# A change to a kernel

A Trainium2 kernel in Tile. Each change is traced through the code before it is run; then its result is given, and at the end why.

## The inputs

From the reference program:

~~~python
D_MODEL = 1024
BATCH = 1
SEQ = 512
DEPTH = 2
GRID_W = 64
CTX_LEN = 256
N_BRANCH = 4
BRANCH_W = 512
HY_CH = 512
HY_ORDER = 2
HY_BANDS = 16
HY_EMB = 1 + 2 * HY_BANDS
HY_FFN = 64
HY_MIN_DECAY = 3.07
HY_MAX_DECAY = 15.35
GA_HEADS = 4
GA_KV = 2
GA_HD = 128
ML_HEADS = 4
ML_HD = 128
ML_CHUNK = 64
ML_GATES = 2 * 2 * ML_HEADS
WA_HEADS = 8
WA_KV = 2
WA_HD = 64
WINDOW = 128
Q_BLOCK = 128
ROPE_BASE = 10000.0
D_FF = 4 * D_MODEL
EPS = 1e-6
NEG_INF = -1e30
HY_COLS = 3 * HY_CH
GA_COLS = (GA_HEADS + 2 * GA_KV) * GA_HD
ML_COLS = 4 * ML_HEADS * ML_HD + ML_GATES
WA_COLS = (WA_HEADS + 2 * WA_KV) * WA_HD
GATE_COLS = N_BRANCH * D_MODEL
N_IN = HY_COLS + GA_COLS + ML_COLS + WA_COLS + GATE_COLS
kernel_name = "hybrid_parallel_gated_diffusion_block"
_first_inputs = setup_inputs
_narrow_inputs = setup_inputs
~~~

The reference program's inputs, by name, type and shape:

~~~text
x: float32 [1, 512, 1024]
c: float32 [1, 1024]
ctx: float32 [1, 256, 1024]
c_ctx: float32 [1024]
w_mod: float32 [2, 1024, 6144]
b_mod: float32 [2, 6144]
ln1_g: float32 [2, 1024]
ln2_g: float32 [2, 1024]
w_in: float32 [2, 1024, 9488]
hy_conv_w: float32 [2, 3, 1536]
hy_conv_b: float32 [2, 1536]
hy_pe_w1: float32 [2, 33, 64]
hy_pe_b1: float32 [2, 64]
hy_freq: float32 [2, 2, 64]
hy_pe_w2: float32 [2, 64, 64]
hy_pe_b2: float32 [2, 64]
hy_pe_w3: float32 [2, 64, 2048]
hy_decay: float32 [2, 2048]
hy_skip: float32 [2, 2, 512]
ga_q_g: float32 [2, 128]
ga_k_g: float32 [2, 128]
ml_conv_w: float32 [2, 3, 1024]
ml_conv_b: float32 [2, 1024]
ml_gate_b: float32 [2, 16]
ml_norm_g: float32 [2, 512]
wa_sink: float32 [2, 8]
w_up: float32 [2, 4, 512, 1024]
w_out: float32 [2, 1024, 1024]
mlp_w1: float32 [2, 1024, 4096]
mlp_b1: float32 [2, 4096]
mlp_w2: float32 [2, 4096, 1024]
mlp_b2: float32 [2, 1024]
final_g: float32 [1024]
~~~

## The kernel

This version passes the check below. Parts that the changes do not touch are left out, as marked.

~~~python
import itertools
import math
from collections import deque
from contextlib import ExitStack
import numpy as np
import concourse.bass as bass
import concourse.tile as tile
from concourse import mybir
from concourse._compat import with_exitstack
F32 = mybir.dt.float32
F32R = mybir.dt.float32r
I32 = mybir.dt.int32
AF = mybir.ActivationFunctionType
ALU = mybir.AluOpType
AX = mybir.AxisListType
PSUM = bass.MemoryType.PSUM
DRAM = bass.MemoryType.DRAM
P = 128
D = 1024
KD = D // P
SEQ = 512
CTX = 256
TOT = SEQ + CTX
DEPTH = 2
EPS = 1e-6
NEG = -1e30
HY0, GA0, ML0, WA0, GT0 = 0, 1536, 2560, 4624, 5392
LAT = (0, SEQ)
CTXS = (SEQ, CTX)
NT, NS = 17, 8
LEAD = 7.0
MAGIC = 12582912.0
class Unit:
    def __init__(self, lab, body, pre=None, kind=None, end=False, after=0.0):
        self.lab, self.body, self.pre, self.kind, self.end, self.after = lab, body, pre, kind, end, after
        self.loaded = False
VROWS = [
# ... lines 38 to 41 left out
def host_constants():
# ... lines 43 to 52 left out
    pos = np.arange(SEQ)
# ... lines 54 to 64 left out
    for n in (SEQ, CTX):
        N = 2 * n
        bins = np.concatenate([np.arange(n // 2), n - 1 - np.arange(n // 2)])
        tt = np.arange(n // 2)
# ... lines 69 to 88 left out
def hybrid_block(ctx: ExitStack, tc: tile.TileContext, I, C, out, dbg=None, stop=None):
    nc = tc.nc
    dbg = dbg or {}
    cp = ctx.enter_context(tc.tile_pool(name="const", bufs=1))
    hp = ctx.enter_context(tc.tile_pool(name="hpool", bufs=1))
    rp = ctx.enter_context(tc.tile_pool(name="raw", bufs=4))
    wp = ctx.enter_context(tc.tile_pool(name="wsplit", bufs=6))
    sp = ctx.enter_context(tc.tile_pool(name="slots", bufs=1))
    tp = ctx.enter_context(tc.tile_pool(name="tiny", bufs=18))
    pp = ctx.enter_context(tc.tile_pool(name="psum", bufs=1, space=PSUM))
    dp = ctx.enter_context(tc.tile_pool(name="scratch", bufs=1, space=DRAM))
    cnt, ph, clk, last, busy = [0], ["pre"], [0.0], [None], [False]
    def uid(s):
        cnt[0] += 1
        return f"{ph[0]}__{s}_{cnt[0]}"
    def slot(dt=F32, name="s"):
        return sp.tile([P, TOT], dt, tag="t", name=uid(name), bufs=NT)
    def big(dt=F32, name="s"):
        return sp.tile([P, 1024], dt, tag="s", name=uid(name), bufs=NS)
    def tiny(w, name="t"):
        return tp.tile([P, w], F32, tag=f"t{w}", name=uid(name))
    def p2():
        return pp.tile([P, 1024], F32, tag="p2", name=uid("p2"), bufs=2)
    def p1():
        return pp.tile([P, 512], F32, tag="p1", name=uid("p1"), bufs=2)
    def pf1():
        return pp.tile([P, 512], F32, tag="m", name=uid("m"), bufs=2)
    def yslot():
        return sp.tile([P, TOT], F32R, tag="y", name=uid("y"), bufs=8)
    def fslot(name):
        return sp.tile([P, TOT], F32, tag="y", name=uid(name), bufs=8)
    def gslot():
        return sp.tile([P, TOT], F32, tag="g", name=uid("g"), bufs=4)
    def acc_tile(segs, filler=False):
        if filler:
            return [(t0, n, pf1()[:, :n]) for t0, n in segs]
        w, t = span(segs), p2()
        return [(w.start, w.stop - w.start, t[:, w])]
    def dram(shape, name):
        return dp.tile(shape, F32, tag=name, name=name)
    def dump(name, ap, dst=None):
        if name in dbg:
            nc.sync.dma_start(dbg[name] if dst is None else dst(dbg[name]), ap)
    def const(name, shape, src=None, dt=F32, eng=None):
        t = cp.tile(shape, dt, tag=name, name=name)
        if src is not None:
            (eng or nc.sync).dma_start(t, src)
        return t
    def ts(o, i, a, b, op0, op1=None, eng=None):
        if op1 is None:
            (eng or nc.vector).tensor_scalar(o, i, a, None, op0)
        else:
            (eng or nc.vector).tensor_scalar(o, i, a, b, op0, op1)
    def tt(o, a, b, op, eng=None):
        (eng or nc.vector).tensor_tensor(o, a, b, op)
    def stt(o, a, s, b, op0, op1):
        nc.vector.scalar_tensor_tensor(o, a, s, b, op0, op1)
    def act(o, i, f, bias=0.0, scale=1.0, accum=None):
        if accum is None:
            nc.scalar.activation(o, i, f, bias=bias, scale=scale)
        else:
            nc.scalar.activation(o, i, f, bias=bias, scale=scale, accum_out=accum)
    def low(H, L, src, heng=None, leng=None):
        if heng is nc.vector:
            nc.vector.tensor_copy(H, src)
        else:
            nc.scalar.copy(H, src)
        tt(L, src, H.bitcast(F32), ALU.subtract, eng=leng)
    def in_order(ins, cost):
        if last[0] is not None:
            tc.add_manual_dep(ins.ins, last[0].ins.name, mybir.DependencyInfo(
                mybir.DependencyClass.NoSync, mybir.DependencyReason.DATA), reason="order")
        last[0] = ins
        clk[0] += cost
    def mm(ps, a, b, start, stop_, pos=None):
        n = int(np.prod(ps.shape[1:]))
        if a.dtype == F32R:
            cost = n * (0.43e-3 if n >= 256 else 1.7e-3)
        else:
            cost = max(n * 1.7e-3, 0.214) if n > 2 else 0.47
        if pos is None:
            in_order(nc.tensor.matmul(ps, lhsT=a, rhs=b, start=start, stop=stop_), cost)
        else:
            in_order(nc.tensor.matmul(ps, lhsT=a, rhs=b, start=start, stop=stop_, tile_position=pos),
                     cost * ps.shape[0] / P)
    def mm3(ps, a, b, start, stop_):
        mm(ps, a[0], b[0], start, False)
        mm(ps, a[0], b[1], False, False)
        mm(ps, a[1], b[0], False, stop_)
    def tr(o, i):
        n = i.partition_size() if hasattr(i, "partition_size") else i.shape[0]
        in_order(nc.tensor.transpose(o, i, ident[:n, :n]), 0.109)
# ... lines 181 to 199 left out
    spec = {}
    for l, n in ((0, SEQ), (0, CTX), (1, SEQ)):
        spec[l, n] = dram([2, 4, n // P, 2, P, P], f"spec{l}_{n}")
# ... lines 203 to 207 left out
    def load_vectors(l):
        vt = cp.tile([P, 256], F32, tag=f"vec{l}", name=f"vec{l}")
        raw = [slot(name="vraw"), slot(name="vraw")]
        nc.vector.memset(raw[1][:, :P], 0.0)
        for nm, k in VROWS:
            b = vbase[nm]
            if nm.endswith("_gs"):
                src = I[nm[:-1]][l].rearrange("(h x f) -> h x f", h=2, x=2)
                for h in range(2):
                    for x in range(2):
                        d0 = h * 64 + (1 - x) * 32
                        nc.sync.dma_start(raw[b // P][b % P : b % P + 1, d0 : d0 + 32], src[h, x : x + 1, :])
                continue
            src = I[nm][l]
            if len(src.shape) == 2:
                src = src.rearrange("a (r c) -> (a r) c", c=P)
            else:
                src = src.rearrange("(r c) -> r c", c=P)
            o = 0
            while o < k:
                m = min(k - o, P - (b + o) % P)
                nc.sync.dma_start(raw[(b + o) // P][(b + o) % P : (b + o) % P + m, :P], src[o : o + m, :])
                o += m
        ps = p1()
        for j in range(2):
            tr(ps[:, j * P : (j + 1) * P], raw[j][:, :P])
        nc.vector.tensor_copy(vt, ps[:, :256])
        return vt
    def vcol(vt, nm, i=0):
        b = vbase[nm] + i
        return vt[:, b : b + 1]
    def rawtile():
        return rp.tile([P, 512], F32, tag="raw", name=uid("raw"))
    def whalf():
        return [wp.tile([P, 512], F32R, tag=f"w{x}", name=uid(f"w{x}")).rearrange("p (k n) -> p k n", k=4) for x in "HL"]
    def load(src):
        raw = rawtile().rearrange("p (k n) -> p k n", k=4)
        if callable(src):
            src(raw)
        else:
            nc.sync.dma_start(raw, src.rearrange("(k p) n -> p k n", p=P))
        H, L = whalf()
        low(H, L, raw, leng=nc.gpsimd)
        return H, L
    def wcols(src, x):
        return src[512 * x : 512 * x + 512]
    def proj(ps, halves, mov):
        last_ = len(halves) - 1
        for x, half in enumerate(halves):
            if half is None:
                continue
            H, L = half
# ... lines 260 to 266 left out
    def now(g):
        for lat in g:
            clk[0] += lat or 0.0
    def span(segs):
        a = min(s[0] for s in segs)
        b = max(s[0] + s[1] for s in segs)
        return slice(a, b)
    def rsqrt_cols(o, src, n, scale=1.0):
        a, y, t = tiny(8, "ra"), tiny(8, "ry"), tiny(8, "rt")
        A, Y, T = a[:, :n], y[:, :n], t[:, :n]
        ts(A, src, scale, EPS, ALU.mult, ALU.add)
        ts(Y.bitcast(I32), A.bitcast(I32), -0.5, float(0x5F3759DF), ALU.mult, ALU.add)
        ts(A, A, -0.5, None, ALU.mult)
        for i in range(3):
            tt(T, Y, Y, ALU.mult)
            tt(T, T, A, ALU.mult)
            stt(o if i == 2 else Y, T, 1.5, Y, ALU.add, ALU.mult)
    def bcast_cols(ps, cols, n):
        for j in range(n):
            mm(ps[:, j * P : (j + 1) * P], cols[:, j : j + 1].to_broadcast([P, P]), ident, True, True)
# ... lines 287 to 292 left out
    scp = const("scp", [P, KD, 32])
    nc.vector.memset(scp, 0.0)
    nc.vector.tensor_copy(scp[:, :, 0:2], pcc[:, 0:16].rearrange("p (v k) -> p k v", v=2))
    modT = [const(f"modT{l}", [P, 48, 2]) for l in range(DEPTH)]
    def mod_block(l, vt, j):
        S = {}
        def pre(b, x):
            def f():
                S[b, x] = rawtile().rearrange("p (k n) -> p k n", k=4)
                c0 = j * 512 + b * P
                nc.sync.dma_start(S[b, x], I["w_mod"][l][512 * x : 512 * x + 512, c0 : c0 + P].rearrange("(k p) n -> p k n", p=P))
            return f
        def body(b, x):
            if (b, x) == (0, 0):
                S["ps"] = pf1()
            ps, rv = S["ps"], S.pop((b, x))
            for g in range(4):
                mm(ps[32 * g : 32 * g + 32, b * P : (b + 1) * P], scp[:, 4 * x + g, :], rv[:, g, :],
                   x == 0, x == 1, pos=(0, 32 * g))
            if (b, x) == (3, 1):
                S["ev"] = gslot()
                nc.scalar.copy(S["ev"][:, :512], ps)
            yield 0.0
        def finish():
            pm = pf1()
            for b in range(4):
                mm(pm[:, b * 64 : (b + 1) * 64], S["ev"][:, b * P : (b + 1) * P], sel, True, True)
            bb = vbase["b_mod"] + 4 * j
            tt(modT[l][:, 4 * j : 4 * j + 4, :], pm[:, :256].rearrange("p (b n) -> p b n", b=4)[:, :, 0:2],
               vt[:, bb : bb + 4].unsqueeze(2).to_broadcast([P, 4, 2]), ALU.add)
            yield 0.0
        lab = f"mod{l}"
        us = [Unit(lab, body(b, x), pre(b, x), "r", end=(b, x) == (3, 1)) for b in range(4) for x in range(2)]
        return us, Unit(lab, finish(), end=True)
    def mod_scale(l, vt, which, gname):
        t = cp.tile([P, KD, 2], F32, tag=f"msc{l}{which}", name=f"msc{l}_{which}")
        g = vt[:, vbase[gname] : vbase[gname] + KD].unsqueeze(2).to_broadcast([P, KD, 2])
        stt(t, modT[l][:, which * 8 : which * 8 + 8, :], 1.0, g, ALU.add, ALU.mult)
        return t
    def rms_stat(xs, segs):
        w = span(segs)
        a = slot(name="ssq")
        for k in range(KD):
            if k == 0:
                act(a[:, w], xs[0][:, w], AF.Square)
# ... lines 338 to 343 left out
        ps = p1()
# ... lines 345 to 352 left out
    def norm_mod(xs, segs, sc, sh, hH, hL):
        pb = yield from rms_stat(xs, segs)
        w = span(segs)
        for k in range(KD):
            t, f = slot(name="nt"), slot(name="nf")
            tt(t[:, w], xs[k][:, w], pb[:, w], ALU.mult)
            for i, (t0, n) in enumerate(segs):
                v = 0 if t0 == 0 else 1
                q = slice(t0, t0 + n)
                act(hH[:, k, q], t[:, q], AF.Identity, bias=sh[:, k, v : v + 1], scale=sc[:, k, v : v + 1])
                ts(f[:, q], t[:, q], sc[:, k, v : v + 1], sh[:, k, v : v + 1], ALU.mult, ALU.add)
            tt(hL[:, k, w], f[:, w], hH[:, k, w].bitcast(F32), ALU.subtract)
        yield 4.0
    def conv3(u, ps, w0, w1, w2, b):
        cuts = []
        for t0, n, ap in ps:
            cuts += [(t0, n, ap)] if n <= 512 else [(t0, 512, ap[:, :512]), (t0 + 512, n - 512, ap[:, 512:])]
        for t0, n, ap in cuts:
            e = t0 + n
            act(u[:, t0:e], ap, AF.Identity, bias=b, scale=w1)
            stt(u[:, t0 + 1 : e], ap[:, : n - 1], w0, u[:, t0 + 1 : e], ALU.mult, ALU.add)
            stt(u[:, t0 : e - 1], ap[:, 1:], w2, u[:, t0 : e - 1], ALU.mult, ALU.add)
    rs_t = {}
    def sine(o, src, b, fr, n):
        a, r = fslot(name="sa"), fslot(name="sr")
        A, R = a[0:64, :n], r[0:64, :n]
        ts(A, src, b, fr, ALU.add, ALU.mult)
        ts(R, A, 1.0 / (2 * math.pi), MAGIC, ALU.mult, ALU.add)
        ts(R, R, MAGIC, None, ALU.subtract)
        c1 = 6.28125
        c2 = float(np.float32(2 * math.pi - c1))
        stt(A, R, -c1, A, ALU.mult, ALU.add)
        stt(A, R, -c2, A, ALU.mult, ALU.add)
        ts(A, A, 3.1415925, -3.1415925, ALU.min, ALU.max)
        act(o, A, AF.Sin)
    def filter_spectrum(l, n):
        kt, nb = n // P, n // 256
        zt, mw = fslot(name="zt"), fslot(name="mw")
        nc.sync.dma_start(zt[0:33, :n], C[f"zt{n}"])
        nc.sync.dma_start(mw[0:33, 0:64], I["hy_pe_w1"][l])
        nc.sync.dma_start(mw[0:64, 64:128], I["hy_pe_w2"][l])
        cols = tiny(8, "fcol")
        for j, src in enumerate((I["hy_pe_b1"][l], I["hy_pe_b2"][l], I["hy_freq"][l, 0], I["hy_freq"][l, 1])):
            nc.sync.dma_start(cols[0:64, j : j + 1], src.rearrange("(p o) -> p o", o=1))
        ps = pf1()
        mm(ps[0:64, :n], mw[0:33, 0:64], zt[0:33, :n], True, True)
        h1 = fslot(name="h1")
        sine(h1[0:64, :n], ps[0:64, :n], cols[0:64, 0:1], cols[0:64, 2:3], n)
        yield 6.0
        ps = pf1()
        mm(ps[0:64, :n], mw[0:64, 64:128], h1[0:64, :n], True, True)
        h2 = fslot(name="h2")
        sine(h2[0:64, :n], ps[0:64, :n], cols[0:64, 1:2], cols[0:64, 3:4], n)
        yield 6.0
        tabs = []
        for nm in ("fc", "fs"):
            t = big(name=nm)
            tv = t[:, : kt * n // 2].rearrange("p (k n) -> p k n", k=kt)
            nc.sync.dma_start(tv, C[f"{nm}{n}"].rearrange("(k p) n -> p k n", p=P))
            tabs.append(tv)
        rs = const(f"rs{l}_{n}", [P, 8])
        rs_t[l, n] = rs
        sd = spec[l, n]
        for o in range(2):
            for hf in range(2):
                dec, w3 = fslot(name="dec"), fslot(name="w3")
                for d in range(2):
                    c0 = (o * 2 + d) * 512 + hf * 256
# ... lines 421 to 426 left out
                for k in range(kt):
                    pf = pf1()
                    mm(pf, h2[0:64, k * P : (k + 1) * P], w3[0:64, :512], True, True)
                    env, f = fslot(name="env"), fslot(name="filt")
                    act(env[:, :512], dec[:, :512], AF.Exp, scale=ntn[n][:, k : k + 1])
                    tt(f[:, :512], pf, env[:, :512], ALU.mult)
# ... lines 433 to 435 left out
                    else:
                        act(env[:, :512], f[:, :512], AF.Square)
                        tt(acc[:, :512], acc[:, :512], env[:, :512], ALU.add, eng=nc.gpsimd)
                    ab = abs_[k // 2][:, (k % 2) * 512 : (k % 2) * 512 + 512]
                    tt(ab[:, 0:256], f[:, 0:256], f[:, 256:512], ALU.add, eng=nc.gpsimd)
                    tt(ab[:, 256:512], f[:, 0:256], f[:, 256:512], ALU.subtract, eng=nc.gpsimd)
                    yield 1.0
                yield 3.0
                tt(acc[:, 0:256], acc[:, 0:256], acc[:, 256:512], ALU.add)
                pc = pf1()
                for c in range(2):
                    mm(pc[:, c : c + 1], acc[:, c * P : (c + 1) * P], ones, True, True)
                r0 = o * 4 + hf * 2
                rsqrt_cols(rs[:, r0 : r0 + 2], pc[:, 0:2], 2)
                for ri in range(2):
                    for b in range(nb):
                        pe = pf1()
                        for par in range(2):
                            ks = range(par * kt // 2, (par + 1) * kt // 2)
                            for k in ks:
                                mm(pe[:, par * 256 : par * 256 + 256], tabs[ri][:, k, b * P : (b + 1) * P],
                                   abs_[k // 2][:, (k % 2) * 512 + ri * 256 : (k % 2) * 512 + ri * 256 + 256], k == ks[0], k == ks[-1])
                        od, kk = fslot(name="od"), fslot(name="kk")
                        nc.scalar.copy(od[:, :256], pe[:, 256:512])
                        tt(kk[:, 0:256], pe[:, 0:256], od[:, :256], ALU.add)
                        tt(kk[:, 256:512], pe[:, 0:256], od[:, :256], ALU.subtract)
                        for m in range(2):
                            nc.sync.dma_start(sd[o, hf * 2 : hf * 2 + 2, m * nb + b, ri, :, :].rearrange("c p n -> p c n"),
                                              kk[:, m * 256 : m * 256 + 256].rearrange("p (c n) -> p c n", c=2))
                        yield 0.5
    def hview(hH, hL):
        return lambda k: (hH[:, k, :], hL[:, k, :])
    def intake(l, specs, mov):
        def weights(col, segs, permute, use):
            w = I["w_in"][l][:, col : col + P]
            return [load((lambda raw, x=x: permute(raw, x)) if permute else wcols(w, x)) for x in range(2)]
        while busy[0]:
            yield 0.4
        busy[0] = True
        ahead = weights(*specs[0])
        yield LEAD
        for i, (col, segs, permute, use) in enumerate(specs):
            W = ahead
            if i + 1 < len(specs):
                ahead = weights(*specs[i + 1])
            ps = acc_tile(segs)
            yield from proj(ps, W, mov)
            use(ps)
        busy[0] = False
    def evac(dst, ps, f=None):
        for t0, n, ap in ps:
            (f or nc.scalar.copy)(dst[:, t0 : t0 + n], ap)
    def tokens_major(v, segs):
        dst = p2()
        for t0, n in segs:
            for j in range(t0 // P, (t0 + n) // P):
                tr(dst[:, j * P : (j + 1) * P], v[:, j * P : (j + 1) * P])
        return dst
    def window_branch(l, vt, mov, segs, ymk):
# ... lines 495 to 501 left out
        def rope(ps, sg):
# ... lines 503 to 512 left out
            H, L = slot(F32R, "wqH"), slot(F32R, "wqL")
# ... lines 514 to 517 left out
        K, Q, Y, PY = {}, {}, {}, {}
        def query(j):
            def perm(raw, x):
                for r in range(2):
                    c0 = WA0 + (j + 4 * r) * 64
                    nc.sync.dma_start(raw[:, :, r * 64 : r * 64 + 64],
                                      wcols(I["w_in"][l][:, c0 : c0 + 64], x).rearrange("(k p) n -> p k n", p=P))
            def use(ps):
                Q[j] = rope(ps, segs)
            return 0, segs, perm, use
        def use_k(ps):
            K[0] = rope(ps, full)
# ... lines 530 to 532 left out
        V = slot(name="wV")
# ... lines 534 to 536 left out
        def step(j, i, r):
# ... lines 538 to 583 left out
                    PT = slot(name="wpt")
# ... lines 585 to 607 left out
    def global_branch(l, vt, mov, segs, ymk):
# ... lines 609 to 619 left out
        def take(ps):
            s, sq = slot(name="gr"), slot(name="gsq")
            evac(s, ps)
            evac(sq, ps, lambda d, a: act(d, a, AF.Square))
            return s, sq
        def prep(s, sq, sg, nm, normed):
# ... lines 626 to 653 left out
            H, L = slot(F32R, "gqH"), slot(F32R, "gqL")
# ... lines 655 to 657 left out
        K, Q, Y = {}, {}, {}
        def key(kv):
            def use_k(ps):
                K[kv] = take(ps)
            def use_v(ps):
                V = slot(name="vT")
                evac(V, ps)
                K[kv] += (V,)
            return [(GA0 + 512 + kv * P, full, None, use_k), (GA0 + 768 + kv * P, full, None, use_v)]
        def query(h):
            def use(ps):
                Q[h] = take(ps)
            return GA0 + h * P, segs, None, use
        def rows(kv, h):
            yield from intake(l, (key(kv) if kv is not None else []) + [query(h)], mov)
            if kv is not None:
                s, sq, v = K[kv]
                pt = tokens_major(v, full)
                V = slot(name="gV")
                nc.vector.tensor_copy(V[:, :TOT], pt[:, :TOT])
                kH, kL, _ = yield from prep(s, sq, full, "ga_k_g", True)
                K[kv] = kH, kL, V
            else:
                yield 2.0
            Q[h] = yield from prep(*Q[h], segs, "ga_q_g", False)
        def step(h, i):
# ... lines 684 to 704 left out
            PT = big(name="gpt")
# ... lines 706 to 725 left out
    def mlstm_branch(l, vt, mov, segs, ymk):
# ... lines 727 to 730 left out
        raw = rawtile()
        nc.sync.dma_start(raw[:, :128].rearrange("p (k n) -> p k n", k=KD),
                          I["w_in"][l][:, ML0 + 2048 : ML0 + 2064].rearrange("(k p) n -> p k n", p=P))
        W = []
        for x in range(2):
            H, L = (t.rearrange("p k n -> p (k n)") for t in whalf())
# ... lines 737 to 748 left out
        G = slot(name="mG")
        evac(G, pg, lambda d, a: ts(d, a, gb[:, 0:1], None, ALU.add))
        ab, e = slot(name="mab"), slot(name="me")
# ... lines 752 to 762 left out
        B, A, M = slot(name="mB"), slot(name="mA"), slot(name="mM")
# ... lines 764 to 783 left out
        R = big(name="mR")
# ... lines 785 to 794 left out
        for x, (src, dst, js) in enumerate(((A, colA, range(6)), (E2, colE, range(6)), (Sx, colS, range(4, 6)))):
# ... lines 796 to 804 left out
        def silu_conv(ps, ci, sg):
            u, o = slot(name="mu"), slot(name="mq")
            conv3(u, ps, vcol(vt, "ml_conv_w", ci), vcol(vt, "ml_conv_w", 8 + ci),
                  vcol(vt, "ml_conv_w", 16 + ci), vcol(vt, "ml_conv_b", ci))
            q = span(sg)
            th = slot(name="mth")
            act(th[:, q], u[:, q], AF.Tanh, scale=0.5)
            stt(o[:, q], th[:, q], 1.0, u[:, q], ALU.add, ALU.mult)
            return o
# ... lines 814 to 816 left out
        S = {}
        def head(h):
            T = {}
            def use(nm, f):
                def g(ps):
                    T[nm] = f(ps)
                return g
            def take_v(ps):
                v = slot(name="vT")
                evac(v, ps)
                return v
# ... lines 828 to 833 left out
            V = big(name="mV")
# ... lines 835 to 838 left out
        def mix(h):
# ... lines 840 to 859 left out
            for d in range(2):
                cidx = 32 * d + h
                MB, MD = big(name="MB"), slot(name="MD")
# ... lines 863 to 962 left out
    def hyena_branch(l, vt, mov, segs, ymk):
# ... lines 964 to 981 left out
        U = {}
        def inputs(ct):
            U[ct] = [slot(name="hu") for _ in range(3)]
            def spec_(g):
                ci = g * 4 + ct
                return (HY0 + ci * P, segs, None,
                        lambda ps: conv3(U[ct][g], ps, vcol(vt, "hy_conv_w", ci), vcol(vt, "hy_conv_w", 12 + ci),
                                         vcol(vt, "hy_conv_w", 24 + ci), vcol(vt, "hy_conv_b", ci)))
            yield from intake(l, [spec_(g) for g in range(3)], mov)
        def conv(ct, o, t0, n):
# ... lines 992 to 1010 left out
            X = big(name="X")
# ... lines 1012 to 1042 left out
        def mix(ct):
            for o in range(2):
                yield from pipe([conv(ct, o, t0, n) for t0, n in segs])
                yield 5.0
            ymk(ct)(None, U[ct][0], nc.gpsimd)
# ... lines 1048 to 1051 left out
    def ymaker(l, n, segs):
        yd = dram([4, 2, P, TOT], f"yd{l}_{n}")
        w = span(segs)
        def mk(j):
            H, L = slot(F32R, "yH"), slot(F32R, "yL")
            def put(seg=None, src=None, leng=None):
                if src is not None:
                    q = w if seg is None else slice(seg[0], seg[0] + seg[1])
                    src = src[:, w] if seg is None else src[:, : seg[1]]
                    low(H[:, q], L[:, q], src, leng=leng)
                if seg is None:
                    for x, t in enumerate((H, L)):
                        nc.sync.dma_start(yd[j, x][:, w], t[:, w].bitcast(F32))
                    dump(f"y{'abcd'[n]}{l}", H[:, w].bitcast(F32), lambda d: d[j][:, w])
            return put
        return yd, mk
    def gate_units(l, n, m, mov, segs, put, after=0.0):
        W, T = {}, {}
        src = I["w_in"][l][:, GT0 + n * D + m * P : GT0 + n * D + (m + 1) * P]
        def pre(x):
            def f():
                W[x] = load(wcols(src, x))
            return f
        def body(x):
            if x == 0:
                T["ps"] = acc_tile(segs, True)
            yield from proj(T["ps"], [None] * x + [W.pop(x)] + [None] * (1 - x), mov)
            if x:
                put(T["ps"])
        return [Unit(f"gt{l}", body(x), pre(x), "w", end=x == 1, after=after) for x in range(2)]
    def pipe(gens, depth=2):
        it, live, more = iter(gens), [], True
        while True:
            while more and len(live) < depth:
# ... lines 1086 to 1088 left out
                else:
                    live.append([g, clk[0]])
            if not live:
                return
            e = next((e for e in live if e[1] <= clk[0] + 1e-6), None)
            if e is None:
                yield min(e[1] for e in live) - clk[0]
                continue
            try:
                e[1] = next(e[0]) + clk[0]
            except StopIteration:
                live.remove(e)
            yield 0.0
    jobs, side = deque(), deque()
    cur = [None, 0.0, False]
    def prefetch():
        n = {"w": 0, "r": 0}
        if cur[0] is not None and cur[0].kind:
            n[cur[0].kind] += 1
        for u in itertools.islice(jobs, 12):
            if u.pre is None:
                continue
            if not u.loaded:
                if n[u.kind] >= 2 or u.after > clk[0] + 1e-6:
                    return
                ph[0] = u.lab
                u.pre()
                u.loaded, u.after = True, clk[0] + LEAD
            n[u.kind] += 1
    def next_fill():
        if cur[0] is not None:
            return cur[1]
        t = jobs[0].after if jobs else 1e9
        if side and not cur[2]:
            t = min(t, side[0].after)
        return t
    def fill_step():
        mine, t = ph[0], clk[0] + 1e-6
        if cur[0] is None:
            if side and not cur[2] and side[0].after <= t:
                q = side
            else:
                prefetch()
                ph[0] = mine
                if not jobs or jobs[0].after > t:
                    return False
                q = jobs
            cur[0], cur[1] = q.popleft(), 0.0
            if q is jobs:
                cur[2] = not cur[0].end
                prefetch()
        if cur[1] > t:
            ph[0] = mine
            return False
        ph[0] = cur[0].lab
        try:
            cur[1] = next(cur[0].body) + clk[0]
        except StopIteration:
            cur[0] = None
        ph[0] = mine
        return True
    def run(lab, gen, pace=0):
        ready, i = clk[0], 0
        while True:
            if ready <= clk[0] + 1e-6:
                ph[0] = lab
                try:
                    ready = next(gen) + clk[0]
                except StopIteration:
                    return
                i += 1
                if pace and i % pace == 0:
                    fill_step()
            elif not fill_step():
                clk[0] = min(ready, max(next_fill(), clk[0] + 0.05))
    def drain(q=None):
        while cur[0] is not None or jobs or side:
            if not fill_step():
                clk[0] = max(next_fill(), clk[0] + 0.05)
    def side_steps(lab, g):
        def one(u):
            lat = next(g, None)
            if lat is not None:
                side.appendleft(Unit(lab, None, end=True, after=clk[0] + lat))
                side[0].body = one(side[0])
            yield 0.0
        u = Unit(lab, None, end=True)
        u.body = one(u)
        side.append(u)
    def up_weights(l, n, m):
        src = I["w_up"][l, n][:, m * P : (m + 1) * P]
        def perm(raw):
            for r in range(2):
                nc.sync.dma_start(raw[64 * r : 64 * r + 64],
                                  src[256 * r : 256 * r + 256, :].rearrange("(k p) n -> p k n", p=64))
        return load(perm if n == 3 else src)
    def y_load(yd, w, tile_):
        ys = []
        for j in range(4):
            t = [tile_() for _ in range(2)]
            for x in range(2):
                nc.sync.dma_start(t[x][:, w].bitcast(F32), yd[j, x][:, w])
            ys.append(t)
        return ys
    def merge_units(l, n, mov, segs, yd, gd=None, first=False):
        w = span(segs)
        T = {}
        after = clk[0] + 6.0
        def tanh_to(m):
            def put(ps):
                T["g", m] = gslot()
                evac(T["g", m], ps, lambda d, a: act(d, a, AF.Tanh, scale=0.5))
            return put
        def pre(m):
            def f():
                if m == 0:
                    T["y"] = y_load(yd, w, yslot)
                T["w", m] = up_weights(l, n, m)
                if gd is not None:
                    sg = gslot()
                    nc.sync.dma_start(sg[:, w], gd[m][:, w])
                    act(sg[:, w], sg[:, w], AF.Tanh, scale=0.5)
                    T["g", m] = sg
                if not first:
                    T["a", m] = gslot()
                    nc.sync.dma_start(T["a", m][:, w], accd[m][:, w])
            return f
        def body(m):
            pu = acc_tile(segs, True)
            yield from proj(pu, [T.pop(("w", m))], lambda k: T["y"][k])
            sg = T.pop(("g", m))
            for t0, c, ap in pu:
                stt(sg[:, t0 : t0 + c], sg[:, t0 : t0 + c], 1.0, ap, ALU.add, ALU.mult)
            if not first:
                ac = T.pop(("a", m))
                tt(ac[:, w], sg[:, w], ac[:, w], ALU.add, eng=nc.gpsimd)
                sg = ac
            nc.sync.dma_start(accd[m][:, w], sg[:, w])
        us = []
        for m in range(KD):
            if gd is None:
                us += gate_units(l, n, m, mov, segs, tanh_to(m), after)
            us.append(Unit(f"mg{n}x{l}", body(m), pre(m), "w", end=True, after=after))
        return us
    def last_merge(l, n, gd, segs, yd, out_):
        w = span(segs)
        ys = y_load(yd, w, lambda: slot(F32R, "y0"))
        for m in range(KD):
# ... lines 1237 to 1245 left out
            H, L = yslot(), big(F32R, "mL")
            low(H[:, w], L[:, w], ac[:, w])
            out_.append((H, L))
    def residual(x, ps, g, k):
        for t0, n, ap in ps:
            for a, b, v in ((0, SEQ, 0), (SEQ, TOT, 1)):
                a, b = max(a, t0), min(b, t0 + n)
                if a < b:
                    stt(x[:, a:b], ap[:, a - t0 : b - t0], g[:, k, v : v + 1], x[:, a:b], ALU.mult, ALU.add)
    def out_proj(l, mov, segs):
        xs = []
        w = span(segs)
        for k in range(KD):
            x = slot(name="x")
            nc.sync.dma_start(x[:, w], xd[k][:, w])
            W = [load(wcols(I["w_out"][l][:, k * P : (k + 1) * P], h)) for h in range(2)]
            ps = acc_tile(segs)
            now(proj(ps, W, lambda i: mov[i]))
            residual(x, ps, modT[l][:, 16:24, :], k)
            xs.append(x)
        return xs
    def mlp(l, vt, xs, mov, segs):
        w = span(segs)
        g2 = modT[l][:, 40:48, :]
        gb = const(f"g2b{l}", [P, 16])
        gbv = gb.rearrange("p (k v) -> p k v", v=2)
        tt(gbv, g2, vt[:, vbase["mlp_b2"] : vbase["mlp_b2"] + KD].unsqueeze(2).to_broadcast([P, KD, 2]), ALU.mult)
        for k in range(KD):
            for t0, n in segs:
                v = 0 if t0 == 0 else 1
                q = slice(t0, t0 + n)
                ts(xs[k][:, q], xs[k][:, q], gbv[:, k, v : v + 1], None, ALU.add, eng=None)
        def up(c):
            a = []
            for j in range(4):
                f = c * 4 + j
                ps = acc_tile(segs)
                W = [load(wcols(I["mlp_w1"][l][:, f * P : (f + 1) * P], h)) for h in range(2)]
                yield from proj(ps, W, mov)
                r, q = slot(name="mr"), slot(name="mq")
                evac(r, ps, lambda d, a: act(d, a, AF.Relu, bias=vcol(vt, "mlp_b1", f)))
                tt(q[:, w], r[:, w], r[:, w], ALU.mult, eng=nc.gpsimd)
                H, L = yslot(), big(F32R, "aL")
                low(H[:, w], L[:, w], q[:, w])
                a.append((H, L))
            return a
        def down(c, a):
            for m in range(KD):
                ps = acc_tile(segs)
                W = load(I["mlp_w2"][l][c * 512 : (c + 1) * 512, m * P : (m + 1) * P])
                yield from proj(ps, [W], lambda k: a[k])
                residual(xs[m], ps, g2, m)
        prev = None
        for c in range(8):
            a = yield from up(c)
            if prev is not None:
                yield from down(c - 1, prev)
            prev = a
        yield from down(7, prev)
    full = [LAT, CTXS]
    vts = {}
    vts[0] = load_vectors(0)
    xs = []
    toks = []
    for j in range(6):
        t = big(name="xin")
        src = I["x"][0][j * P : (j + 1) * P, :] if j < 4 else I["ctx"][0][(j - 4) * P : (j - 3) * P, :]
        nc.sync.dma_start(t, src)
        toks.append(t)
    for k in range(KD):
        ps = p2()
        for j in range(6):
            tr(ps[:, j * P : (j + 1) * P], toks[j][:, k * P : (k + 1) * P])
        x = slot(name="x")
        nc.scalar.copy(x[:, :TOT], ps[:, :TOT])
        xs.append(x)
    def spill(xs, w):
        for k in range(KD):
            nc.sync.dma_start(xd[k][:, w], xs[k][:, w])
    def first_mod(us):
        loads = [u for u in us if u.pre]
        for u in loads[:2]:
            u.pre()
        yield LEAD
        i = 2
        for u in us:
            yield from u.body
            if u.pre:
                if i < len(loads):
                    loads[i].pre()
                    i += 1
                yield 0.8
    def mod_units(l, js):
        blocks = [mod_block(l, vts[l], j) for j in js]
        us = list(blocks[0][0])
        for a, b in zip(blocks, blocks[1:] + [None]):
            if b is not None:
                us += b[0]
            us.append(a[1])
        return us
    side_steps("spec0", itertools.chain(filter_spectrum(0, SEQ), filter_spectrum(0, CTX)))
    run("mod0", first_mod(mod_units(0, range(4))))
    for l in range(DEPTH):
        segs = full if l < DEPTH - 1 else [LAT]
        w = span(segs)
        vt = vts[l]
        if l:
            side_steps(f"spec{l}", filter_spectrum(l, SEQ))
        sc1 = mod_scale(l, vt, 1, "ln1_g")
        hH = hp.tile([P, KD, TOT], F32R, tag="hH", name=uid("hH"))
        hL = hp.tile([P, KD, TOT], F32R, tag="hL", name=uid("hL"))
        run(f"norm{l}", norm_mod(xs, full, sc1, modT[l][:, 0:8, :], hH, hL))
        spill(xs, span(segs))
        mov = hview(hH, hL)
        for k in range(KD):
            if f"h{l}" in dbg:
                dump(f"h{l}", hH[:, k, :].bitcast(F32), lambda d, k=k: d[k])
        gd = {n: dram([KD, P, TOT], f"gate{l}_{n}") for n in (2, 0)}
        def store_to(n, m):
            def put(ps):
                sg = gslot()
                evac(sg, ps)
                nc.sync.dma_start(gd[n][m][:, w], sg[:, w])
            return put
        blocks, done = [mod_block(l, vt, j) for j in range(4, 12)], None
        for i, (n, m) in enumerate((n, m) for n in (2, 0) for m in range(KD)):
            jobs.extend(gate_units(l, n, m, mov, segs, store_to(n, m)))
            if done is not None:
                jobs.append(done)
                done = None
            if i % 2 == 0:
                jobs.extend(blocks[i // 2][0])
                done = blocks[i // 2][1]
        yds = {}
        for n, lab, branch in ((3, "wa", window_branch), (1, "ga", global_branch), (2, "ml", mlstm_branch),
                               (0, "hy", hyena_branch)):
            yds[n], mk = ymaker(l, n, segs)
            run(f"{lab}{l}", branch(l, vt, mov, segs, mk))
            if n:
                jobs.extend(merge_units(l, n, mov, segs, yds[n], gd.get(n), first=n == 3))
            while n == 1 and side:
                if not fill_step():
                    clk[0] = max(next_fill(), clk[0] + 0.05)
        drain()
        sc2 = mod_scale(l, vt, 4, "ln2_g")
        res = []
        run(f"mg0x{l}", last_merge(l, 0, gd[0], segs, yds[0], res))
        ts(modT[l][:, 16:24, :], modT[l][:, 16:24, :], 0.5, None, ALU.mult)
        ph[0] = f"out{l}"
        xs = out_proj(l, res, segs)
        for k in range(KD):
            dump(f"xm{l}", xs[k][:, w], lambda d, k=k: d[k][:, w])
        hH = hp.tile([P, KD, TOT], F32R, tag="hH", name=uid("hH"))
        hL = hp.tile([P, KD, TOT], F32R, tag="hL", name=uid("hL"))
        run(f"nrm2x{l}", norm_mod(xs, segs, sc2, modT[l][:, 24:32, :], hH, hL))
        if l + 1 < DEPTH:
            vts[l + 1] = load_vectors(l + 1)
            jobs.extend(mod_units(l + 1, range(4)))
        run(f"mlp{l}", mlp(l, vt, xs, hview(hH, hL), segs), pace=5)
        drain()
        for k in range(KD):
            dump(f"xo{l}", xs[k][:, w], lambda d, k=k: d[k][:, w])
    ph[0] = "fin"
    fg = slot(name="fg")
    nc.sync.dma_start(fg[0:8, :P], I["final_g"].rearrange("(k p) -> k p", p=P))
    pf = p1()
    tr(pf[:, 0:8], fg[0:8, :P])
    fgc = tiny(8, "fgc")
    nc.vector.tensor_copy(fgc, pf[:, 0:8])
    got = {}
    def stat():
        got["pb"] = yield from rms_stat(xs, [LAT])
# ... lines 1418 to 1422 left out
        ps = p2()
# ... lines 1424 to 1431 left out
_INS = ["x", "c", "ctx", "c_ctx", "w_mod", "b_mod", "ln1_g", "ln2_g", "w_in", "hy_conv_w", "hy_conv_b",
# ... lines 1433 to 1435 left out
def kernel(**inputs):
# ... lines 1437 to 1440 left out
    def add(dst, name, key, a):
        a = np.ascontiguousarray(a)
        arrays[key] = a
        dst[name] = nc.dram_tensor(key, a.shape, mybir.dt.from_np(a.dtype), kind="ExternalInput").ap()
# ... lines 1445 to 1448 left out
    out = nc.dram_tensor("out_0_dram", (1, SEQ, D), F32, kind="ExternalOutput").ap()
# ... lines 1450 to 1454 left out
~~~

## The check

Each version is built for the chip and then run in the instruction-level simulator with its race detector on. The run must end, and the outputs must be finite and agree with the reference within bounds. A version can fail by a data race, a semaphore race, a deadlock, NaN or inf, wrong values, a read of memory that it has not written, or a refusal by the build. The simulator fills memory that was never written with NaN and refuses most reads of bytes that still belong to an earlier tile. Tile gives a tile its slot at its first write; tiles of one tag take their slots in the order in which the code first writes them, while other ready work may be reordered; a deadlock over slots is found when the kernel is built.

## Change 1, to the kernel above

~~~diff
--- before.py
+++ after.py
@@ -303,15 +303,15 @@
                 nc.sync.dma_start(S[b, x], I["w_mod"][l][512 * x : 512 * x + 512, c0 : c0 + P].rearrange("(k p) n -> p k n", p=P))
             return f
         def body(b, x):
-            if (b, x) == (0, 0):
+            if x == 0:
                 S["ps"] = pf1()
+                if b == 0:
+                    S["ev"] = gslot()
             ps, rv = S["ps"], S.pop((b, x))
             for g in range(4):
-                mm(ps[32 * g : 32 * g + 32, b * P : (b + 1) * P], scp[:, 4 * x + g, :], rv[:, g, :],
-                   x == 0, x == 1, pos=(0, 32 * g))
-            if (b, x) == (3, 1):
-                S["ev"] = gslot()
-                nc.scalar.copy(S["ev"][:, :512], ps)
+                mm(ps[32 * g : 32 * g + 32, 0:P], scp[:, 4 * x + g, :], rv[:, g, :], x == 0, x == 1, pos=(0, 32 * g))
+            if x:
+                nc.scalar.copy(S["ev"][:, b * P : (b + 1) * P], ps[:, 0:P])
             yield 0.0
         def finish():
             pm = pf1()
@@ -322,7 +322,7 @@
                vt[:, bb : bb + 4].unsqueeze(2).to_broadcast([P, 4, 2]), ALU.add)
             yield 0.0
         lab = f"mod{l}"
-        us = [Unit(lab, body(b, x), pre(b, x), "r", end=(b, x) == (3, 1)) for b in range(4) for x in range(2)]
+        us = [Unit(lab, body(b, x), pre(b, x), "r", end=x == 1) for b in range(4) for x in range(2)]
         return us, Unit(lab, finish(), end=True)
     def mod_scale(l, vt, which, gname):
         t = cp.tile([P, KD, 2], F32, tag=f"msc{l}{which}", name=f"msc{l}_{which}")
@@ -385,25 +385,30 @@
         stt(A, R, -c2, A, ALU.mult, ALU.add)
         ts(A, A, 3.1415925, -3.1415925, ALU.min, ALU.max)
         act(o, A, AF.Sin)
+    def filter_hidden(l, ns):
+        for n in ns:
+            zt, mw = fslot(name="zt"), fslot(name="mw")
+            nc.sync.dma_start(zt[0:33, :n], C[f"zt{n}"])
+            nc.sync.dma_start(mw[0:33, 0:64], I["hy_pe_w1"][l])
+            nc.sync.dma_start(mw[0:64, 64:128], I["hy_pe_w2"][l])
+            cols = tiny(8, "fcol")
+            for j, src in enumerate((I["hy_pe_b1"][l], I["hy_pe_b2"][l], I["hy_freq"][l, 0], I["hy_freq"][l, 1])):
+                nc.sync.dma_start(cols[0:64, j : j + 1], src.rearrange("(p o) -> p o", o=1))
+            yield 5.0
+            ps = pf1()
+            mm(ps[0:64, :n], mw[0:33, 0:64], zt[0:33, :n], True, True)
+            h1 = fslot(name="h1")
+            sine(h1[0:64, :n], ps[0:64, :n], cols[0:64, 0:1], cols[0:64, 2:3], n)
+            yield 6.0
+            ps = pf1()
+            mm(ps[0:64, :n], mw[0:64, 64:128], h1[0:64, :n], True, True)
+            hidden[l, n] = fslot(name="h2")
+            sine(hidden[l, n][0:64, :n], ps[0:64, :n], cols[0:64, 1:2], cols[0:64, 3:4], n)
+        yield 6.0
+    hidden = {}
     def filter_spectrum(l, n):
         kt, nb = n // P, n // 256
-        zt, mw = fslot(name="zt"), fslot(name="mw")
-        nc.sync.dma_start(zt[0:33, :n], C[f"zt{n}"])
-        nc.sync.dma_start(mw[0:33, 0:64], I["hy_pe_w1"][l])
-        nc.sync.dma_start(mw[0:64, 64:128], I["hy_pe_w2"][l])
-        cols = tiny(8, "fcol")
-        for j, src in enumerate((I["hy_pe_b1"][l], I["hy_pe_b2"][l], I["hy_freq"][l, 0], I["hy_freq"][l, 1])):
-            nc.sync.dma_start(cols[0:64, j : j + 1], src.rearrange("(p o) -> p o", o=1))
-        ps = pf1()
-        mm(ps[0:64, :n], mw[0:33, 0:64], zt[0:33, :n], True, True)
-        h1 = fslot(name="h1")
-        sine(h1[0:64, :n], ps[0:64, :n], cols[0:64, 0:1], cols[0:64, 2:3], n)
-        yield 6.0
-        ps = pf1()
-        mm(ps[0:64, :n], mw[0:64, 64:128], h1[0:64, :n], True, True)
-        h2 = fslot(name="h2")
-        sine(h2[0:64, :n], ps[0:64, :n], cols[0:64, 1:2], cols[0:64, 3:4], n)
-        yield 6.0
+        h2 = hidden[l, n]
         tabs = []
         for nm in ("fc", "fs"):
             t = big(name=nm)
@@ -437,9 +442,9 @@
                         act(env[:, :512], f[:, :512], AF.Square)
                         tt(acc[:, :512], acc[:, :512], env[:, :512], ALU.add, eng=nc.gpsimd)
                     ab = abs_[k // 2][:, (k % 2) * 512 : (k % 2) * 512 + 512]
-                    tt(ab[:, 0:256], f[:, 0:256], f[:, 256:512], ALU.add, eng=nc.gpsimd)
-                    tt(ab[:, 256:512], f[:, 0:256], f[:, 256:512], ALU.subtract, eng=nc.gpsimd)
-                    yield 1.0
+                    tt(ab[:, 0:256], f[:, 0:256], f[:, 256:512], ALU.add)
+                    tt(ab[:, 256:512], f[:, 0:256], f[:, 256:512], ALU.subtract)
+                    yield 2.0
                 yield 3.0
                 tt(acc[:, 0:256], acc[:, 0:256], acc[:, 256:512], ALU.add)
                 pc = pf1()
@@ -462,7 +467,11 @@
                         for m in range(2):
                             nc.sync.dma_start(sd[o, hf * 2 : hf * 2 + 2, m * nb + b, ri, :, :].rearrange("c p n -> p c n"),
                                               kk[:, m * 256 : m * 256 + 256].rearrange("p (c n) -> p c n", c=2))
-                        yield 0.5
+                        yield 1.2
+    def filters(l, ns):
+        yield from filter_hidden(l, ns)
+        for n in ns:
+            yield from filter_spectrum(l, n)
     def hview(hH, hL):
         return lambda k: (hH[:, k, :], hL[:, k, :])
     def intake(l, specs, mov):
@@ -1099,44 +1108,40 @@
             except StopIteration:
                 live.remove(e)
             yield 0.0
-    jobs, side = deque(), deque()
-    cur = [None, 0.0, False]
+    jobs, side, mods = deque(), deque(), deque()
+    cur = [None, 0.0, None]
     def prefetch():
-        n = {"w": 0, "r": 0}
-        if cur[0] is not None and cur[0].kind:
-            n[cur[0].kind] += 1
-        for u in itertools.islice(jobs, 12):
-            if u.pre is None:
-                continue
-            if not u.loaded:
-                if n[u.kind] >= 2 or u.after > clk[0] + 1e-6:
-                    return
-                ph[0] = u.lab
-                u.pre()
-                u.loaded, u.after = True, clk[0] + LEAD
-            n[u.kind] += 1
+        for q, kind in ((jobs, "w"), (mods, "r")):
+            n = 1 if cur[0] is not None and cur[0].kind == kind else 0
+            for u in itertools.islice(q, 6):
+                if u.pre is None:
+                    continue
+                if n >= 2 or not u.loaded and u.after > clk[0] + 1e-6:
+                    break
+                if not u.loaded:
+                    ph[0] = u.lab
+                    u.pre()
+                    u.loaded, u.after = True, clk[0] + LEAD
+                n += 1
+    def queues():
+        if cur[2] is not None:
+            return [cur[2]] if cur[2] else []
+        return [q for q in (side, mods, jobs) if q]
     def next_fill():
         if cur[0] is not None:
             return cur[1]
-        t = jobs[0].after if jobs else 1e9
-        if side and not cur[2]:
-            t = min(t, side[0].after)
-        return t
+        return min([q[0].after for q in queues()] + [1e9])
     def fill_step():
         mine, t = ph[0], clk[0] + 1e-6
         if cur[0] is None:
-            if side and not cur[2] and side[0].after <= t:
-                q = side
-            else:
-                prefetch()
-                ph[0] = mine
-                if not jobs or jobs[0].after > t:
-                    return False
-                q = jobs
+            prefetch()
+            ph[0] = mine
+            q = next((q for q in queues() if q[0].after <= t and (q[0].loaded or not q[0].pre)), None)
+            if q is None:
+                return False
             cur[0], cur[1] = q.popleft(), 0.0
-            if q is jobs:
-                cur[2] = not cur[0].end
-                prefetch()
+            cur[2] = None if cur[0].end else q
+            prefetch()
         if cur[1] > t:
             ph[0] = mine
             return False
@@ -1161,8 +1166,8 @@
                     fill_step()
             elif not fill_step():
                 clk[0] = min(ready, max(next_fill(), clk[0] + 0.05))
-    def drain(q=None):
-        while cur[0] is not None or jobs or side:
+    def drain():
+        while cur[0] is not None or jobs or side or mods:
             if not fill_step():
                 clk[0] = max(next_fill(), clk[0] + 0.05)
     def side_steps(lab, g):
@@ -1304,7 +1309,6 @@
         yield from down(7, prev)
     full = [LAT, CTXS]
     vts = {}
-    vts[0] = load_vectors(0)
     xs = []
     toks = []
     for j in range(6):
@@ -1312,6 +1316,7 @@
         src = I["x"][0][j * P : (j + 1) * P, :] if j < 4 else I["ctx"][0][(j - 4) * P : (j - 3) * P, :]
         nc.sync.dma_start(t, src)
         toks.append(t)
+    vts[0] = load_vectors(0)
     for k in range(KD):
         ps = p2()
         for j in range(6):
@@ -1343,19 +1348,21 @@
                 us += b[0]
             us.append(a[1])
         return us
-    side_steps("spec0", itertools.chain(filter_spectrum(0, SEQ), filter_spectrum(0, CTX)))
+    side_steps("spec0", filters(0, (SEQ, CTX)))
     run("mod0", first_mod(mod_units(0, range(4))))
     for l in range(DEPTH):
         segs = full if l < DEPTH - 1 else [LAT]
         w = span(segs)
         vt = vts[l]
         if l:
-            side_steps(f"spec{l}", filter_spectrum(l, SEQ))
+            side_steps(f"spec{l}", filters(l, (SEQ,)))
         sc1 = mod_scale(l, vt, 1, "ln1_g")
         hH = hp.tile([P, KD, TOT], F32R, tag="hH", name=uid("hH"))
         hL = hp.tile([P, KD, TOT], F32R, tag="hL", name=uid("hL"))
         run(f"norm{l}", norm_mod(xs, full, sc1, modT[l][:, 0:8, :], hH, hL))
         spill(xs, span(segs))
+        if l + 1 < DEPTH:
+            vts[l + 1] = load_vectors(l + 1)
         mov = hview(hH, hL)
         for k in range(KD):
             if f"h{l}" in dbg:
@@ -1367,25 +1374,20 @@
                 evac(sg, ps)
                 nc.sync.dma_start(gd[n][m][:, w], sg[:, w])
             return put
-        blocks, done = [mod_block(l, vt, j) for j in range(4, 12)], None
-        for i, (n, m) in enumerate((n, m) for n in (2, 0) for m in range(KD)):
-            jobs.extend(gate_units(l, n, m, mov, segs, store_to(n, m)))
-            if done is not None:
-                jobs.append(done)
-                done = None
-            if i % 2 == 0:
-                jobs.extend(blocks[i // 2][0])
-                done = blocks[i // 2][1]
+        mods.extend(mod_units(l, range(4, 12)))
+        for n in (2, 0):
+            for m in range(KD):
+                jobs.extend(gate_units(l, n, m, mov, segs, store_to(n, m)))
         yds = {}
         for n, lab, branch in ((3, "wa", window_branch), (1, "ga", global_branch), (2, "ml", mlstm_branch),
                                (0, "hy", hyena_branch)):
             yds[n], mk = ymaker(l, n, segs)
             run(f"{lab}{l}", branch(l, vt, mov, segs, mk))
+            while n == 3 and side:
+                if not fill_step():
+                    clk[0] = max(next_fill(), clk[0] + 0.05)
             if n:
                 jobs.extend(merge_units(l, n, mov, segs, yds[n], gd.get(n), first=n == 3))
-            while n == 1 and side:
-                if not fill_step():
-                    clk[0] = max(next_fill(), clk[0] + 0.05)
         drain()
         sc2 = mod_scale(l, vt, 4, "ln2_g")
         res = []
@@ -1399,8 +1401,7 @@
         hL = hp.tile([P, KD, TOT], F32R, tag="hL", name=uid("hL"))
         run(f"nrm2x{l}", norm_mod(xs, segs, sc2, modT[l][:, 24:32, :], hH, hL))
         if l + 1 < DEPTH:
-            vts[l + 1] = load_vectors(l + 1)
-            jobs.extend(mod_units(l + 1, range(4)))
+            mods.extend(mod_units(l + 1, range(4)))
         run(f"mlp{l}", mlp(l, vt, xs, hview(hH, hL), segs), pace=5)
         drain()
         for k in range(KD):
~~~

### Trace

1. The diff, hunk by hunk.
- `mod_block.body`: one `pf1()` tile (tag "m", 2 slots) per b, output columns `0:P`; `S["ev"]` (tag "g", 4 slots) filled in four copies; `end=x == 1`.
- `filter_hidden`, `hidden`: both h2 tiles (tag "y", 8 slots) are made before any spectrum.
- `ab` add and subtract move from GpSimd to VectorE; yields change; `filters` is new.
- Scheduler: new queue `mods`; `prefetch`, `queues`, `fill_step`, `drain` rewritten.
- `load_vectors(0)` follows the `xin` loads; `load_vectors(l + 1)` follows `spill` (tags "t", "p1", "vec1").
- Mod blocks 4..11 go to `mods`; `side` is drained after branch 3, before `merge_units`.

2. PSUM in `body`. At x = 0, g = 0..3 write partitions 32g..32g+31, columns 0:128, with start set; x = 1 adds onto them. The Trainium skill, "PSUM — Partial Sum Buffer", states that a first matmul clears bits per bank and quadrant, and that different column tiles may share a bank. Each b owns a tile and each g a quadrant, so no group clears another. ScalarE reads `ps[:, 0:P]`, all written. `ev` columns 0:128 (b = 0) through 384:512 (b = 3) are written before `finish` reads them. Values agree with the old layout.

3. Tag "m" across units. Unit (b, 0) has `end` false, so `cur[2] = mods` and `queues()` returns only `mods`. Unit (b, 1) is loaded by `prefetch`, so the lock resolves. Gate units lock `jobs` likewise with two tiles. In `first_mod`, a side step can fall between (b, 0) and (b, 1), with one "m" slot held and one free; a side step's tiles are read within that step, and the old code held `ps` over eight units. No cycle here.

4. Tag "g". `ev` of block j now lives from its first copy at (0, 1) to `finish(j)`, which `mod_units` places after all eight units of block j+1. At most two `ev` tiles are live, since block j+2 starts after `finish(j)`. A `store_to` tile is written and stored at once, which makes 3 of 4. Merge units need more: for n = 3, `T["g", m]` one tile; for n = 1, prefetched `T["a", m]` tiles plus a gate tile. `jobs` is first-in first-out behind 32 gate units and `mods` has priority, so the 72 mod units probably end before the merges. Whether they do depends on clock costs in `proj`, partly left out. A possible deadlock, not a shown one.

5. Weight loads. Kind "r": at most 2 raw tiles held for `mods`; kind "w" raw tiles are freed by `low` inside `load`. That leaves 2 of 4 "raw" slots. The "wH"/"wL" count for filler is still 2, of 6. The counts match the old limits.

6. Tag "y" in `filter_hidden(0, (SEQ, CTX))`. For n = 512, first writes are zt, mw, then sa, sr, h1, then sa, sr, h2; zt is freed after the first matmul, mw and h1 after the second. For n = 256 the same with h2(512) held: peak h2, mw, h1 or h2, sa, sr and zt, at most 6 of 8. `hidden = {}` exists before any generator runs, and `hidden[l, n]` is written by `sine` on `[0:64, :n]` before the read `h2[0:64, k * P : (k + 1) * P]`, k < n/128.

7. Tag "y" in `filter_spectrum(0, 512)`, now with one more tile held, h2(256), whose reader comes only in the next spectrum. Does the set that must coexist exceed 8?
- Printed: h2(512), h2(256), `dec`, `w3` stay through the k loop: 4.
- `env` and `f` coexist in `tt(f, pf, env)`: 6.
- `acc` and `abs_[0]`, `abs_[1]` (kt = 4) also stay. Their allocation is in lines 421 to 426, left out.
- `abs_` is sliced `[(k % 2) * 512 : ... + 512]`, up to column 1024, wider than the 768 of a "y" tile as `fslot` makes it, so it is not an `fslot`; 1024 is the width of `big`.
- `acc[:, :512]` fits an `fslot`; counted as one, the total is 7 of 8.
- `env` and `f` of trip k are read within trip k, so trip k+1 only waits for their release. After the loop: two h2, `od`, `kk`, `acc` briefly. The next `dec` and `w3` follow released ones.
The added tile fits with one slot spare.

8. Other users of "y" while `side` is live. `y_load(yd, w, yslot)` takes 8 tiles in `pre(0)` of a merge. In the new code `while n == 3 and side` stands before `jobs.extend(merge_units(...))`. `side` is empty once the unit where `next(g, None)` returns None is popped; that unit may not yet have run its body when the loop exits. Its remaining code is the tail of `filter_spectrum` after the last `yield 1.2`, which writes nothing. All filter tiles are thus issued before the first merge. Layer 1 repeats this with one h2. `mlp` and `last_merge` run with `side` empty. Branch internals are left out and, of the pool `slots`, print only `slot` and `big`.

9. Tag "s" (8 slots). `tabs` (2) and presumably `abs_` (2) are held beside the window branch, as before. The six `xin` tiles are freed by transposes issued before any side step. The side drain now ends before `global_branch`, which lowers pressure on "s".

10. `load_vectors(1)` after `spill`. It takes two "t" slots (17) while up to 8 `xs` await their spill DMAs: 10, all with readers already issued. Its `p1()` follows the norm; `pb` readers in `norm_mod` are issued before it. `raw[0][:, :P]` coverage is as in the old call. `vec1` has its own tag. In the prologue, the sync queue loads `xin` first, and the two `tr` calls precede the input transposes in the `in_order` chain, depending on DMAs and the memset of `raw[1]`.

11. Data order of `modT`. Blocks 0..3 fill columns 0:16, read by `sc1` and the norm after `run("mod0")` or after the `drain()` that ends `mlp`. Blocks 4..11 fill 16:48, first read after `drain()`, which now includes `mods`; `mod_units` appends every `finish`, block 11 included. During `mlp0`, `mods` uses "g", "m" and 2 raw slots, while `mlp` uses `p2` and transient raw tiles.

12. VectorE `tt` on `ab` and `f`: both inputs SBUF, fp32, starting at partition 0, so the two-quadrant hang of the Trainium skill, "VectorE: DVE Perf Modes", does not arise; Tile orders them after `tt(f, pf, env)` and before the `pe` matmuls. `spec` and `rs_t` are complete before `hyena_branch`. No pool grows.

13. Weighing. No fault is certain. The possible ones are slot deadlocks: "g" if a long-lived `ev` overlaps the merges (step 4), then "y" with the extra h2 (step 7, 7 of 8). The riskiest new access is the eight-tile `y_load` against the held `hidden` tiles, closed by `while n == 3 and side` ahead of `merge_units`. The forecast is a pass, with a build-time deadlock as the main alternative.

Verdict before the run: it passes the check (chance of passing: 66 in 100).

### Result

The version passed the check.

## Why change 1 passed

A near version deadlocked:

~~~text
DeadlockException: Deadlock detected!
Tile mg3x0__y_916_4819 (needed by I-4821, InstDMACopy from kernel.py::1195) is waiting for a slot of tag 'y' of pool 'slots' (bufs=8); all of that tag's slots are held by mg3x0__y_909_4806, mg3x0__y_910_4807, mg3x0__y_911_4810, mg3x0__y_912_4811, mg3x0__y_913_4814, mg3x0__y_914_4815, mg3x0__y_915_4818, spec0__h2_76_406.
Tile mg3x0__raw_1010_5284 (needed by I-5285, InstDMACopy from kernel.py::1187) is waiting for a slot of tag 'raw' of pool 'raw' (bufs=4); all of that tag's slots are held by mod0__raw_942_4942, mod0__raw_943_4949, mod0__raw_997_5210, mod0__raw_998_5217.
[cut]
~~~

From that version to this one:

~~~diff
--- before.py
+++ after.py
@@ -1384,9 +1384,9 @@
             yds[n], mk = ymaker(l, n, segs)
             run(f"{lab}{l}", branch(l, vt, mov, segs, mk))
+            while n == 3 and side:
+                if not fill_step():
+                    clk[0] = max(next_fill(), clk[0] + 0.05)
             if n:
                 jobs.extend(merge_units(l, n, mov, segs, yds[n], gd.get(n), first=n == 3))
-            while n == 1 and side:
-                if not fill_step():
-                    clk[0] = max(next_fill(), clk[0] + 0.05)
         drain()
         sc2 = mod_scale(l, vt, 4, "ln2_g")
~~~

The weakest place is tag "y", 8 slots, shared by `yslot` and `fslot`. `filter_hidden` now makes both `h2` tiles up front, and each stays live until the last `pf` matmul of its own `filter_spectrum`. `pre(0)` of `merge_units` calls `y_load(yd, w, yslot)`: 4 × 2 = 8 tiles, every slot, and each `body(m)` reads all of them, so none is freed early.

The near version queued the branch 3 merge without draining `side` (its drain stood at `n == 1`, after `jobs.extend`). Its message shows seven `mg3x0__y` tiles plus `spec0__h2_76_406` holding the 8 slots, and `mg3x0__y_916_4819` waiting. The printed reader of `h2`, the `pf` matmul, also reads `w3`, a "y" tile; no `w3` is among the holders, so the remaining reads need one written after the waiting tile. The "raw" wait is likely a consequence; the message is cut.

The rule comes from the code and the check: a slot is taken at first write, tiles of one tag are first written in code order, so the tiles that must coexist may not exceed `bufs`. The passing version holds because `while n == 3 and side` precedes `jobs.extend(merge_units(...))`: all readers of `h2` are issued before the first merge load. The kernel before the change drained at `n == 1` and passed; likely its spectra ended before that load, since its yields were shorter and the mod units stood ahead of the merge in `jobs` (not run). The near version's deadlock gives no program, so nothing reached a chip.

The trace in hindsight. Step 8 decided it: the eight tiles of `y_load` against a held `h2`, closed by the drain ahead of `merge_units`; the near version's message names that pair. One sentence of step 8 is false, without effect on the verdict: `fill_step` sets `cur[1]` to 0.0 at the pop and runs `next(cur[0].body)` in the same call, so the last side unit has already run `next(g, None)` when the loop exits. Step 7 ("7 of 8") counted `acc` as a "y" tile and `abs_` as `big` from left-out lines; step 9 repeated that guess, and step 4 rested on clock costs in `proj`. Its guess that the mod units end before the merges did not hold in the near version, where `mod0__raw_942` to `mod0__raw_998` are numbered after `mg3x0__y_916`; for this version it is not shown. The pass settles both open slot doubts for this build: "g" with the longer-lived `ev`, and "y" with the second `h2`, gave no deadlock. It does not confirm the count of 7.

To carry over. When a change reorders interleaved generators or lengthens a tile's life, find any unit that needs every slot of a shared tag at once and check that all readers of other tiles of that tag are issued before its first write.
